# A change to a kernel

A Trainium2 kernel in Tile. Each change is traced through the code before it is run; then its result is given, and at the end why.

## The inputs

From the reference program:

~~~python
D_MODEL = 1024
BATCH = 1
SEQ = 1024
DEPTH = 1
HD = 64
QBLK = 128
A_GROUPS = 3
A_HEADS = 8
A_PATTERNS = ((128, 1), (512, 4), (2048, 16))
A_QKV_W = A_GROUPS * A_HEADS * HD
BRANCH_W = A_HEADS * HD
B_HEADS = 8
B_KV = 2
NSA_CMP_BLK = 32
NSA_CMP_STRIDE = 16
NSA_CMP_HIDDEN = 256
NSA_SEL_BLK = 64
NSA_N_SEL = 16
NSA_WINDOW = 512
C_HEADS = 8
C_KV = 2
C_WINDOW = 128
N_BRANCH = 3
DEEPNORM_ALPHA = (2 * DEPTH) ** 0.25
DEEPNORM_BETA = (8 * DEPTH) ** -0.25
LN_EPS = 1e-5
NEG = -1e30
FORCE_SCORE = 1e4
ATTN_SCALE = HD ** -0.5
IN_WIDTHS = (A_QKV_W, A_QKV_W, A_QKV_W, BRANCH_W,
             B_HEADS * HD, B_KV * HD, B_KV * HD, B_KV * HD, B_KV * HD, B_KV * HD, B_KV * HD,
             BRANCH_W, B_HEADS * 3,
             C_HEADS * HD, C_KV * HD, C_KV * HD, BRANCH_W,
             N_BRANCH * D_MODEL)
IN_COLS = sum(IN_WIDTHS)
kernel_name = "hybrid_dilated_nsa_swa_gated_deepnorm"
_drawn_inputs = setup_inputs
def setup_inputs(seed: int = 0) -> dict:
    key = jax.random.key(seed)
    ks = jax.random.split(key, 11)
    x = jax.random.normal(ks[0], (BATCH, SEQ, D_MODEL), jnp.float32)
    w_in = jax.random.normal(ks[1], (DEPTH, D_MODEL, IN_COLS), jnp.float32) * D_MODEL ** -0.5
    b_in = 0.02 * jax.random.normal(ks[2], (DEPTH, IN_COLS), jnp.float32)
    w_cmp1 = jax.random.normal(ks[3], (DEPTH, 2, NSA_CMP_BLK * HD, NSA_CMP_HIDDEN), jnp.float32) * (NSA_CMP_BLK * HD) ** -0.5
    w_cmp2 = jax.random.normal(ks[4], (DEPTH, 2, NSA_CMP_HIDDEN, HD), jnp.float32) * NSA_CMP_HIDDEN ** -0.5
    cmp_pos = 0.02 * jax.random.normal(ks[5], (DEPTH, 2, NSA_CMP_BLK, HD), jnp.float32)
    sinks = 0.5 * jax.random.normal(ks[6], (DEPTH, C_HEADS), jnp.float32)
    w_branch = jax.random.normal(ks[7], (DEPTH, N_BRANCH, BRANCH_W, D_MODEL), jnp.float32) * (BRANCH_W ** -0.5 * DEEPNORM_BETA)
    w_out = jax.random.normal(ks[8], (DEPTH, D_MODEL, D_MODEL), jnp.float32) * (D_MODEL ** -0.5 * DEEPNORM_BETA)
    ln_g = 1.0 + 0.02 * jax.random.normal(ks[9], (DEPTH, D_MODEL), jnp.float32)
    ln_b = 0.02 * jax.random.normal(ks[10], (DEPTH, D_MODEL), jnp.float32)
    return {"x": x, "w_in": w_in, "b_in": b_in, "w_cmp1": w_cmp1, "w_cmp2": w_cmp2,
            "cmp_pos": cmp_pos, "sinks": sinks, "w_branch": w_branch, "w_out": w_out,
            "ln_g": ln_g, "ln_b": ln_b}
def setup_inputs(seed=0):
    import zlib
    import numpy as np
    out = dict(_drawn_inputs(seed))
    spreads = {}
    factors = {'b_in': 8.0, 'cmp_pos': 64.0, 'sinks': 23.617, 'ln_g': 8.107, 'ln_b': 8.315}
    for name, (base, spread) in spreads.items():
        noise = np.random.default_rng([zlib.crc32(name.encode()), seed]).standard_normal(out[name].shape)
        drawn = base * np.exp(spread * noise) if base else spread * noise
        out[name] = __import__('jax').numpy.asarray(drawn.astype(out[name].dtype))
    for name, factor in factors.items():
        out[name] = (out[name] * factor).astype(out[name].dtype)
    return out
~~~

## The kernel

This version passes the check below. Parts that the changes do not touch are left out, as marked.

~~~python
from contextlib import ExitStack
import numpy as np
import concourse.bass as bass
import concourse.tile as tile
from concourse import mybir
from concourse._compat import with_exitstack
F32 = mybir.dt.float32
F32R = mybir.dt.float32r
AF = mybir.ActivationFunctionType
OP = mybir.AluOpType
PSUM = bass.MemoryType.PSUM
P = 128
S = 1024
D = 1024
KT = 8
NB = 8
BIG = 1.0e30
INIT = 3.0e38
ALPHA = 2.0 ** 0.25
EPS = 1e-5
SEL_W, CMP_W = 1024, 120
TILES = {}
# ... lines 23 to 41 left out
NT = _n
def _columns():
# ... lines 44 to 46 left out
    at = dict(zip(names, np.concatenate([[0], np.cumsum(w)[:-1]])))
    cols = np.zeros((NT, P), np.int64)
    i = np.arange(P)
    for key, n in TILES.items():
# ... lines 51 to 56 left out
        elif key[0] == "mg":
            cols[n] = at["mg"] + 1024 * key[1] + 128 * key[2] + i
        else:
            cols[n] = at[key[0]] + np.where(i < 64, 64 * key[1] + i, 64 * (key[1] + 4) + i - 64)
    return cols, at["bgate"] + np.arange(24)
def _constants():
    f = np.float32
    p = np.arange(P)[:, None]
    u = np.arange(SEL_W)[None, :]
    d = p + 896 - u
    sel = np.where(d >= 0, d, BIG).astype(f)
    v = np.arange(P)[None, :]
    far = np.where(v > p, p + 512 - v, BIG).astype(f)
    u = np.arange(CMP_W)[None, :]
    d = p - 16 * (u - 56) - 31
    cmp_ = np.where(d >= 0, d, BIG).astype(f)
    i, r = p % 32, p // 32
    v = np.arange(256)[None, :]
    d = i + 224 - v
    g1 = np.where((d >= 0) & (d <= 128), 4 * d, BIG).astype(f)
    g2 = np.where((d >= 0) & (d <= 512) & (d % 4 == 0), 4 * d, BIG).astype(f)
    d = 4 * i + r + 128 - v
    g0 = np.where((d >= 0) & (d <= 128), d, BIG).astype(f)
    d = p + 128 - v
    c = np.where((d >= 0) & (d <= 127), d, BIG).astype(f)
    ident = np.eye(P, dtype=f)
    rows = (p >= 31).astype(f)
    summ = ((np.arange(P)[:, None] % 32) == np.arange(24)[None, :]).astype(f)
    return np.concatenate([ident, rows, summ, sel, far, cmp_, g1, g2, g0, c], axis=1)
C_ID, C_ROW, C_SUM, C_SEL = 0, 128, 129, 153
C_A = C_SEL + SEL_W + P + CMP_W
C_C = C_A + 768
C_ALL = C_C + 256
B_STRIP = SEL_W + P + CMP_W
NG, NH, NE, NPS = 23, 30, 6, 4
LAG_MID, LAG_BACK = 3.0, 1.5
NWOP = 18
AHEAD = 2
NPR = 3
C_FIRST, B_FIRST = (0, 0), (5, 3)
A_FILL = {(0, 0): 1, (0, 2): 2, (0, 3): 3, (0, 4): 3, (0, 5): 1, (0, 6): 1, (0, 7): 1, (3, 5): 1}
TAP = None
def tap(name, ap):
    if TAP is not None:
        TAP(name, ap)
@with_exitstack
def trunk(ctx: ExitStack, tc: tile.TileContext, xt, x, w, wg, bt, bg, w1, w2, pos, sinks, wbr, wout,
          lng, lnb, const, out):
    nc = tc.nc
    a_slope = [float(2.0 ** (-8.0 * (i + 1) / 24)) for i in range(24)]
    b_slope = [float(2.0 ** -(i + 1)) for i in range(8)]
    cpool = ctx.enter_context(tc.tile_pool(name="cpool", bufs=1))
    dpsum = tc.tile_pool(name="psum", bufs=8, space=PSUM)
    psum = dpsum.__enter__()
    dram = ctx.enter_context(tc.tile_pool(name="dram", bufs=1, space=bass.MemoryType.DRAM))
    ident = cpool.tile([P, P], F32, name="ident")
    btile = cpool.tile([P, NT], F32, name="btile")
    sink = cpool.tile([P, 8], F32, name="sink")
    nsink = cpool.tile([P, 8], F32, name="nsink")
    gts = cpool.tile([P, 8, 24], F32, name="gts")
    rowm = cpool.tile([P, 1], F32, name="rowm")
    ydram = {}
    hdram = {}
    def load(dst, src):
        nc.sync.dma_start(out=dst, in_=src)
    def store(dst, src):
        nc.sync.dma_start(out=dst, in_=src)
    free = {"act": 0.0, "dve": 0.0, "pool": 0.0, "now": 0.0}
    def busy(e, us):
        free[e] = max(free[e], free["now"]) + us
    def pick(**us):
        e = min(us, key=lambda k: max(free[k], free["now"]) + us[k])
        busy(e, us[e])
        return e
    def width(ap):
        return int(np.prod(ap.shape[1:])) / 1000.0
    def evac_copy(o, i):
        n = width(i)
        if pick(act=0.05 + 0.84 * n, dve=0.07 + 1.04 * n) == "act":
            nc.scalar.copy(o, i)
        else:
            nc.vector.tensor_copy(o, i)
    def high(o, i):
        n = width(i)
        if pick(act=0.1 + 0.84 * n, dve=0.07 + 0.53 * n) == "act":
            nc.scalar.copy(o, i)
        else:
            nc.vector.tensor_copy(o, i)
    def combine(op, o, a, b):
        n = width(a)
        e = nc.gpsimd if pick(dve=0.07 + 1.04 * n, pool=0.1 + 2.2 * n) == "pool" else nc.vector
        e.tensor_tensor(o, a, b, op=op)
    def split(o_hi, o_lo, i):
        high(o_hi, i)
        combine(OP.subtract, o_lo, i, o_hi.bitcast(F32))
    def mm3(ps, hi, lo, mh, ml, first, last):
        n = len(mh)
        for k in range(n):
            h, l = hi[:, k * P:(k + 1) * P], lo[:, k * P:(k + 1) * P]
            nc.tensor.matmul(ps, h, mh[k], start=(first and k == 0), stop=False, skip_group_check=True)
            nc.tensor.matmul(ps, h, ml[k], start=False, stop=False, skip_group_check=True)
            nc.tensor.matmul(ps, l, mh[k], start=False, stop=(last and k == n - 1), skip_group_check=True)
    XOPS = ("b21", "t4", "b22", "t3", "t1", "t2", "b11")
    dpool = tc.tile_pool(name="dpool", bufs=2)
    dp = dpool.__enter__()
    xh, xl = {}, {}
    for o in XOPS:
        xh[o] = [dp.tile([P, 512], F32R, name=f"xh_{o}{j}", bufs=1) for j in range(4)]
        xl[o] = [dp.tile([P, 512], F32R, name=f"xl_{o}{j}", bufs=1) for j in range(4)]
    wgt = dp.tile([P, KT, 32], F32, tag="raw", name="wgt", bufs=2)
    load(wgt, wg)
    gsum = [psum.tile([P, 512], F32, tag="ps", name=f"gs{h}") for h in range(2)]
    for j in range(4):
        r1 = dp.tile([P, S], F32, tag="out", name=f"xr1{j}", bufs=5)
        r2 = dp.tile([P, S], F32, tag="out", name=f"xr2{j}", bufs=5)
        load(r1, xt[j])
        load(r2, xt[4 + j])
        for k, r in ((j, r1), (4 + j, r2)):
            for h in range(2):
                g = k % 4
                nc.tensor.matmul(gsum[h][32 * g:32 * g + 32], wgt[:, k], r[:, h * 512:(h + 1) * 512],
                                 start=(k < 4), stop=(k >= 4), skip_group_check=True, tile_position=(0, 32 * g))
        v = {"b11": r1[:, :512], "b21": r2[:, :512], "b22": r2[:, 512:]}
        b12 = r1[:, 512:]
        for o in ("t1", "t2", "t3", "t4"):
            v[o] = dp.tile([P, 512], F32, tag="st", name=f"x{o}{j}", bufs=4)
        def xsplit(o, j=j, v=v):
            nc.scalar.copy(xh[o][j], v[o])
            nc.vector.tensor_sub(xl[o][j], v[o], xh[o][j].bitcast(F32))
        xsplit("b11")
        nc.gpsimd.tensor_sub(v["t1"], b12, v["b11"])
        nc.gpsimd.tensor_sub(v["t2"], v["b22"], v["t1"])
        xsplit("t2")
        xsplit("t1")
        xsplit("b21")
        nc.gpsimd.tensor_sub(v["t3"], v["b22"], b12)
        nc.gpsimd.tensor_sub(v["t4"], v["b21"], v["t2"])
        xsplit("t3")
        xsplit("b22")
        xsplit("t4")
    load(btile, bt)
    def small_setup():
        load(ident, const[:, C_ID:C_ID + P])
        load(rowm, const[:, C_ROW:C_ROW + 1])
        load(sink, sinks.to_broadcast([P, 8]))
        nc.vector.tensor_scalar(nsink, sink, -1.0, None, op0=OP.mult)
    def gates_b():
        selm = dp.tile([P, 24], F32, tag="sel", name="selm", bufs=1)
        load(selm, const[:, C_SUM:C_SUM + 24])
        bgb = dp.tile([P, 24], F32, tag="sel2", name="bgb", bufs=1)
        load(bgb, bg.to_broadcast([P, 24]))
        gx = dp.tile([P, S], F32, tag="out", name="gx", bufs=5)
        for h in range(2):
            nc.scalar.copy(gx[:, h * 512:(h + 1) * 512], gsum[h])
        gp = psum.tile([P, 8, 24], F32, tag="ps", name="gp")
        for b in range(8):
            nc.tensor.matmul(gp[:, b], gx[:, b * P:(b + 1) * P], selm, start=(b == 0), stop=(b == 7),
                             skip_group_check=True)
        nc.vector.tensor_tensor(gts, gp, bgb[:, None, :].to_broadcast([P, 8, 24]), op=OP.add)
        nc.scalar.activation(gts, gts, AF.Tanh, scale=0.5)
        nc.vector.tensor_scalar(gts, gts, 0.5, 0.5, op0=OP.mult, op1=OP.add)
        nc.vector.tensor_scalar(gts[:, 0, 0:24:3], gts[:, 0, 0:24:3], rowm, None, op0=OP.mult)
    def stack(key, o):
        hi = [dp.tile([P, S], F32R, tag="out", name="hi", bufs=5) for s in range(2)]
        half_ = [(slice(0, 64), slice(64, 128)), (slice(64, 128), slice(0, 64))]
        if key[0] == "aq":
            def view(t):
                return t.rearrange("p (b i r) -> p b r i", b=8, r=4)
# ... lines 225 to 229 left out
        if key[0] in ("bq", "cq"):
            for s, (t, (a, b)) in enumerate(zip(hi, half_)):
                c = -0.125 / b_slope[key[1] + 4 * s]
                nc.scalar.mul(t[a], o[a], c)
                nc.vector.scalar_tensor_tensor(t[b], o[a], c, t[a].bitcast(F32), op0=OP.mult, op1=OP.subtract)
            return hi
        lo = [o.bitcast(F32R), dp.tile([P, S], F32R, tag="out", name="lo", bufs=5)]
# ... lines 237 to 244 left out
    def dense_pair(k1, k2, queue):
        n1, n2 = TILES[k1], TILES[k2]
        raw = dp.tile([P, 2, 1024], F32, tag="raw", name=f"w{n1}", bufs=2)
# ... lines 248 to 256 left out
        for o in ("s1", "s2", "s3", "s4"):
            v[o] = dp.tile([P, 512], F32, tag="st", name=f"{o}_{n1}", bufs=4)
        hi, lo = {}, {}
        def split(o):
            hi[o] = dp.tile([P, 512], F32R, tag="wop", name=f"h{o}_{n1}", bufs=NWOP)
            lo[o] = dp.tile([P, 512], F32R, tag="wop", name=f"l{o}_{n1}", bufs=NWOP)
            nc.scalar.copy(hi[o], v[o])
            nc.gpsimd.tensor_sub(lo[o], v[o], hi[o].bitcast(F32))
# ... lines 265 to 271 left out
        ps = [psum.tile([P, 512], F32, tag="ps", name=f"dn{n1}_{i}") for i in range(5)]
        tm = {o: dp.tile([P, 512], F32, tag="tm", name=f"{o}{n1}", bufs=6) for o in ("c1", "c2", "c5", "c3")}
        def prod(i, a, b, first, last):
            mm3(ps[i], hi[a], lo[a], xh[b], xl[b], first, last)
        o1 = dp.tile([P, S], F32, tag="out", name=f"o{n1}", bufs=5)
        o2 = dp.tile([P, S], F32, tag="out", name=f"o{n2}", bufs=5)
        def half(o, h, key, src):
            r = fold(key)
            if r > 1:
                return (o.rearrange("p (r c) -> p c r", r=r)[:, h * 512 // r:(h + 1) * 512 // r],
                        src.rearrange("p (c r) -> p c r", r=r))
            return o[:, h * 512:(h + 1) * 512], src
        prod(0, "a11", "b11", True, True)
        nc.scalar.copy(tm["c1"], ps[0])
        prod(1, "s2", "t2", True, True)
        nc.vector.tensor_add(tm["c2"], ps[1], tm["c1"])
        prod(2, "s1", "t1", True, True)
        nc.scalar.activation(tm["c5"], ps[2], AF.Identity, bias=b2, scale=1.0)
        prod(0, "a12", "b21", False, True)
        d, e = half(o1, 0, k1, ps[0])
        nc.scalar.activation(d, e, AF.Identity, bias=b1, scale=1.0)
        prod(3, "s3", "t3", True, True)
        nc.vector.tensor_add(tm["c3"], ps[3], tm["c2"])
        d, e = half(o2, 1, k2, tm["c3"])
        nc.gpsimd.tensor_add(d, e, half(o2, 1, k2, tm["c5"])[1])
        prod(2, "s4", "b22", False, True)
        d, e = half(o1, 1, k1, ps[2])
        nc.vector.scalar_tensor_tensor(d, e, b1, half(o1, 1, k1, tm["c2"])[1], op0=OP.add, op1=OP.add)
        prod(4, "a22", "t4", True, True)
        d, e = half(o2, 0, k2, ps[4])
        nc.vector.scalar_tensor_tensor(d, e, b2, half(o2, 0, k2, tm["c3"])[1], op0=OP.add, op1=OP.add)
        for k, o in ((k1, o1), (k2, o2)):
            if k[0] in ("bq", "cq") or k in ("bsk", "bwk", "ck") or k[0] in ("aq", "ak") and k[2] == 0:
                parts = stack(k, o)
                hdram[k] = [dram.tile([P, S], F32, name=f"h{TILES[k]}_{i}") for i in range(len(parts))]
# ... lines 307 to 309 left out
            if k[0] == "av" or k in ("bsv", "bwv", "cv"):
                v_ = dp.tile([P, 8, P], F32, tag="out", name="vt", bufs=5)
                to_tokens(o, v_)
                o = v_.rearrange("p a b -> p (a b)")
            elif k[0] == "mg":
                nc.scalar.activation(o, o, AF.Tanh, scale=0.5)
            elif k[0] in ("ag", "bg", "cg"):
                t_ = dp.tile([P, S], F32, tag="out", name="gt", bufs=5)
                nc.scalar.activation(t_, o, AF.Tanh, scale=0.5)
                nc.vector.scalar_tensor_tensor(t_, t_, 1.0, o, op0=OP.add, op1=OP.mult)
                o = t_
            hdram[k] = dram.tile([P, S], F32, name=f"h{TILES[k]}")
            queue.dma_start(out=hdram[k], in_=o)
    def fold(key):
        if key in ("bck", "bcv"):
            return 2
        return 4 if key[0] in ("aq", "ak", "av") and key[2] > 0 else 1
    def to_tokens(vt, v):
        for h in range(2):
            tp = psum.tile([P, 4, P], F32, tag="ps", name="tv")
            for j in range(4):
                nc.tensor.transpose(tp[:, j], vt[:, (4 * h + j) * P:(4 * h + j + 1) * P], ident)
            evac_copy(v[:, 4 * h:4 * h + 4], tp)
    kc = [cpool.tile([P, 64], F32R, name=f"kc{i}") for i in range(4)]
    vc = cpool.tile([63, 2, 64], F32, name="vc")
    btq = cpool.tile([P, NT], F32, name="btq")
    nc.vector.tensor_scalar(btq, btile, -0.125, None, op0=OP.mult)
    pairs = [(("mg", 0, 0), ("mg", 0, 1)), (("cq", 0), ("cq", 1)), (("cq", 2), ("cq", 3)), ("ck", "cv")]
    for p in (0, 2):
        for g in range(3):
            pairs += [((t, p, g), (t, p + 1, g)) for t in ("aq", "ak", "av")]
    pairs += [("bck", "bcv"), ("bsk", "bwk"), ("bsv", "bwv"), (("bq", 0), ("bq", 1)), (("bq", 2), ("bq", 3))]
    for br in "abc":
        pairs += [((br + "g", p), (br + "g", p + 1)) for p in (0, 2)]
    for b in range(3):
        pairs += [(("mg", b, d), ("mg", b, d + 1)) for d in range(0, 8, 2) if b or d]
    for i, (k1, k2) in enumerate(reversed(pairs)):
        dense_pair(k1, k2, nc.gpsimd if i == len(pairs) - 1 else nc.sync)
        if i == 0:
            small_setup()
# ... lines 350 to 354 left out
    def pool(name, **kw):
        pools[name] = tc.tile_pool(name=name, reuse_waits="tile", **kw)
        return pools[name].__enter__()
    def close(name):
        pools.pop(name).__exit__(None, None, None)
    psum = pool("apsum", bufs=2, space=PSUM)
    ap = pool("ab", bufs=2)
    def slot(name, dt=F32, shape=(P, 1024)):
        return ap.tile(list(shape), dt, tag="g", name=name, bufs=NG)
    def hslot(name, dt=F32, shape=(P, 512)):
        return ap.tile(list(shape), dt, tag="h", name=name, bufs=NH)
    def etile(n, name, i):
        return ap.tile([P, n], F32, tag=f"e{i}", name=name, bufs=NE)
    def small(n, tag):
        return ap.tile([P, n], F32, tag=tag, name=tag, bufs=8)
    def ps_s(shape, name):
        return psum.tile(shape, F32, tag="s", name=name, bufs=NPS)
    def ps_t(shape, name):
        return psum.tile(shape, F32, tag="tr", name=name, bufs=NPR)
    def ps_v(name):
        return psum.tile([P, 4, P], F32, tag="pv", name=name, bufs=8 - NPS - NPR)
    waiting = {"mid": [], "back": []}
    def drain(stage, left):
        q = waiting[stage]
        while q and sum(u[0] for u in q[1:]) >= left:
            u = q.pop(0)
            u[1 if stage == "mid" else 2]()
            if stage == "mid":
                waiting["back"].append(u)
                drain("back", LAG_BACK)
    def unit(us, front, mid, back):
        free["now"] += us
        front()
        waiting["mid"].append([us, mid, back])
        drain("mid", LAG_MID)
    def flush(n=0):
        while waiting["mid"] or waiting["back"]:
            q = waiting["mid" if waiting["mid"] else "back"]
            u = q.pop(0)
            if q is waiting["mid"]:
                u[1]()
                waiting["back"].append(u)
            else:
                u[2]()
            filled(n)
    def softmin(e, ps, strip, init, m, scale=1.0):
        busy("dve", 0.08 + 1.04 * width(e))
        nc.vector.tensor_tensor_reduce(e, ps, strip, scale, init, OP.add, OP.min, m)
    def expo(e, m, den):
        busy("act", 0.28 + 0.84 * width(e))
        nc.scalar.activation(e, e, AF.Exp, bias=m, scale=-1.0, accum_out=den)
    def scale_by(e, c):
        n = width(e)
        to = pick(dve=0.13 + 0.53 * n, pool=0.15 + 2.2 * n, act=0.19 + 0.84 * n)
        if to == "pool":
            nc.gpsimd.tensor_mul(e, e, c.to_broadcast(list(e.shape)))
        elif to == "dve":
            nc.vector.tensor_scalar(e, e, c, None, op0=OP.mult)
        else:
            nc.scalar.activation(e, e, AF.Copy, scale=c)
    def gated(key, pv, gate, cols, view=lambda t: t):
        n = cols.stop - cols.start
        h, c = divmod(cols.start, 512)
        y = hslot("y", shape=(P, n))
        busy("dve", 0.07 + 1.04 * n / 1000)
        nc.vector.tensor_mul(view(y), pv, view(gate))
        if (key, h) not in ydram:
            ydram[key, h] = dram.tile([P, 512], F32, name="y_%s%d_%d" % (*key, h))
        nc.gpsimd.dma_start(out=ydram[key, h][:, c:c + n], in_=y)
    def fetch(key, t):
        load(t if len(t.shape) == 2 else t.rearrange("p a b -> p (a b)"), hdram[key])
        return t
    def branch_steps(br, out_tile, halves=(0, 1), ahead=AHEAD):
        bi = "abc".index(br)
        yh, yl, wt = {}, {}, {}
        def prepare(h, d):
            if d == 0:
                for p in range(4):
                    yr = hslot(f"yr{br}{p}")
                    load(yr, ydram[(br, p), h])
                    yh[h, p] = hslot(f"yh{br}{p}", F32R)
                    yl[h, p] = hslot(f"yl{br}{p}", F32R)
                    split(yh[h, p], yl[h, p], yr)
            raw = hslot(f"wr{br}{d}")
            hi = hslot(f"wh{br}{d}", F32R)
            lo = hslot(f"wl{br}{d}", F32R)
            load(raw, wbr[bi, d])
            split(hi, lo, raw)
            th = hslot(f"th{br}{d}")
            load(th, hdram["mg", bi, d][:, h * 512:(h + 1) * 512])
            wt[h, d] = hi, lo, th
        def step(h, d):
            hi, lo, th = wt[h, d]
            ps = psum.tile([P, 512], F32, tag="s", name="dbr", bufs=NPS)
            mm3(ps, hi, lo, [yh[h, p] for p in range(4)], [yl[h, p] for p in range(4)], True, True)
            m = hslot(f"m{br}{d}")
            busy("dve", 0.6)
            nc.vector.scalar_tensor_tensor(m, th, 1.0, ps, op0=OP.add, op1=OP.mult)
            out_tile(h, d, m)
        todo = [(h, d) for h in halves for d in range(8)]
        steps = [(0, lambda: [prepare(*hd) for hd in todo[:ahead]])]
        for i, hd in enumerate(todo):
            steps.append((2.6, lambda i=i, hd=hd: ([prepare(*x) for x in todo[i + ahead:i + ahead + 1]], step(*hd))))
        return steps
    mdram = {}
    def merge_first(h, d, m):
        mdram[h, d] = dram.tile([P, 512], F32, name=f"m1_{h}{d}")
        store(mdram[h, d], m)
    def merge_add(h, d, m):
        t = hslot(f"ma{d}")
        load(t, mdram[h, d])
        combine(OP.add, m, m, t)
    def merge_next(h, d, m):
        merge_add(h, d, m)
        mdram[h, d] = dram.tile([P, 512], F32, name=f"m2_{h}{d}")
        store(mdram[h, d], m)
    fill = []
    def filled(n=1):
        for _ in range(n):
            if fill:
                us, step = fill.pop(0)
                step()
                free["now"] += us
                for q in waiting.values():
                    if q:
                        q[-1][0] += us
    def compress_steps(which):
        w1s, d = {}, {}
        def tmp(name):
            return hslot(f"{name}{which}")
        def loads():
            h = hdram["bck" if which == 0 else "bcv"]
            d["k2"] = [tmp(f"k2{s}") for s in range(2)]
            for s in range(2):
                for o in range(2):
                    load(d["k2"][s][64 * o:64 * o + 64], h[64 * s:64 * s + 64, 512 * o:512 * o + 512])
            d["pt"] = ap.tile([P, 16], F32, tag="pos", name=f"pos{which}", bufs=2)
            load(d["pt"], pos[which])
            for c in range(4):
                chunk(c)
        def chunk(c):
            w1s[c] = hslot(f"w1_{which}{c}", shape=(P, 2, 256))
            load(w1s[c], w1[which, c])
        def first(c):
            if c == 0:
                d["ph"] = ps_s([P, 256], f"ph{which}")
            if c + 4 < 8:
                chunk(c + 4)
            st = hslot("cst", shape=(P, 2, 128))
            for s in range(2):
                src = d["k2"][s][:, 2 * c:2 * c + 8 * 62 + 2]
                for j in range(2):
                    nc.vector.tensor_scalar(st[:, j, 63 * s:63 * s + 63], src[:, j:j + 8 * 62 + 1:8],
                                            d["pt"][:, 2 * c + j:2 * c + j + 1], None, op0=OP.add)
            for j in range(2):
                nc.tensor.matmul(d["ph"][:126], st[:, j, :126], w1s[c][:, j], start=(c == 0 and j == 0),
                                 stop=(c == 7 and j == 1))
        def gelu():
            x1, x2, th = [tmp(n)[:126, :256] for n in ("cx", "cx2", "cth")]
            nc.scalar.copy(x1, d["ph"][:126])
            nc.vector.tensor_mul(x2, x1, x1)
            nc.vector.tensor_scalar(x2, x2, 0.044715, 1.0, op0=OP.mult, op1=OP.add)
            nc.vector.tensor_mul(x2, x2, x1)
            nc.scalar.activation(th, x2, AF.Tanh, scale=float(np.sqrt(2.0 / np.pi)))
            nc.vector.scalar_tensor_tensor(x1, th, 1.0, x1, op0=OP.add, op1=OP.mult)
            d["x1"] = x1
            d["wt"] = tmp("cw2")[:, :128].rearrange("p (a b) -> p a b", a=2)
            load(d["wt"], w2[which])
        def turn():
            tp = ps_t([P, 2, 126], "xtp")
            for c in range(2):
                nc.tensor.transpose(tp[:, c], d["x1"][:, c * P:(c + 1) * P], ident[:126, :126])
            d["hT"] = tmp("chT")[:, :252].rearrange("p (a b) -> p a b", a=2)
            nc.vector.tensor_copy(d["hT"], tp)
        def second_k():
            hT, wt = d["hT"], d["wt"]
            po = ps_t([P, 64], "pkc")
            for s in range(2):
                for c in range(2):
                    nc.tensor.matmul(po[64 * s:64 * s + 64, :63], wt[:, c], hT[:, c, 63 * s:63 * s + 63],
                                     start=(c == 0), stop=(c == 1), skip_group_check=True)
            t = tmp("kct")[:, :64]
            nc.vector.memset(t, 0.0)
            nc.vector.tensor_scalar(t[:, :63], po[:, :63], 0.5, None, op0=OP.mult)
            for s in range(2):
                a, b = slice(64 * s, 64 * s + 64), slice(64 - 64 * s, 128 - 64 * s)
                for c in (a, b):
                    nc.vector.tensor_copy(kc[s][c], t[a])
                    nc.vector.tensor_sub(kc[2 + s][c], t[a], kc[s][a].bitcast(F32))
        def second_v():
            hT, wt = d["hT"], d["wt"]
            po = ps_t([63, 2, 64], "pvc")
            for s in range(2):
                for c in range(2):
                    nc.tensor.matmul(po[:, s], hT[:, c, 63 * s:63 * s + 63], wt[:, c],
                                     start=(c == 0 and s == 0), stop=(c == 1), skip_group_check=True)
            nc.vector.tensor_scalar(vc, po, 0.5, None, op0=OP.mult)
        return [(0, loads)] + [(1.0, lambda c=c: first(c)) for c in range(8)] + [
            (0, gelu), (0.3, turn), (0.3, second_v if which else second_k)]
    def a_load(p):
        t = {g: [fetch((x, p, g), slot(f"{x}{p}{g}")) for x in ("aq", "ak")] for g in (1, 2)}
        t[0] = [a_near(p, 0)]
        for g in range(3):
            t[g].append(fetch(("av", p, g), slot(f"av{p}{g}", shape=(P, 8, P))))
        return t
    def a_near(p, h):
        ts = [hslot(f"a0_{p}{h}{i}") for i in range(6)]
        for t, src in zip(ts, hdram["aq", p, 0] + hdram["ak", p, 0]):
            load(t, src[:, h * 512:(h + 1) * 512])
        return [t.bitcast(F32R) for t in ts]
    def a_attention(p, t):
        strips = []
        for s in range(2):
            st = slot(f"ast{p}{s}", shape=(P, 768))
            h = 2 * p + s
            for i, g in enumerate((1, 2, 0)):
                nc.vector.tensor_scalar(st[:, 256 * i:256 * i + 256],
                                        con_a[:, 256 * i:256 * i + 256],
                                        a_slope[8 * g + h], None, op0=OP.mult)
            strips.append(st)
        u_, st = fetch(("ag", p), slot(f"ag{p}")), {}
        for b in range(NB):
            if b == 2:
                t[0].insert(1, a_near(p, 1))
            unit(1.6 + 0.1 * b, *a_unit(p, b, t, strips, u_, st))
            filled(A_FILL.get((p, b), 0))
    def a_unit(p, b, t, strips, gate, st):
        v0, (q1, k1, v1), (q2, k2, v2) = t[0][-1], t[1], t[2]
        v1, v2 = [v.rearrange("p (r c) d -> p r c d", r=4) for v in (v1, v2)]
        gb, bl = divmod(b, 4)
        nch = gb + 1
        wid = 32 * (b + 1)
        n0 = 256 if b else 128
        npad = nch * P
        n1 = 2 * nch
# ... lines 590 to 668 left out
    def stacked(key, s, h):
        t = hslot(f"{key[0]}{key[1]}{s}{h}")
        load(t, hdram[key][s][:, h * 512:(h + 1) * 512])
        return t.bitcast(F32R)
    def keys(key, first=None):
        n = 64 if first else 0
        ts = [slot(f"{key}{i}", shape=(P, 1024 + n)) for i in range(4)]
        for i, t in enumerate(ts):
            load(t[:, n:n + 1024], hdram[key][i])
            if first:
                nc.vector.tensor_copy(t[:, :n].bitcast(F32R), first[i])
        return [t.bitcast(F32R) for t in ts]
    def values(key):
        return fetch(key, slot(key, shape=(P, 8, P)))
    def scores(pss, qs, ks, b, c0, n):
        bl = slice(b % 4 * P, b % 4 * P + P)
        for s in range(2):
            for i in range(2):
                nc.tensor.matmul(pss[s], qs[s][:, bl], ks[2 * i + s][:, c0:c0 + n], start=(i == 0), stop=(i == 1))
    def halves(br, us, unit_of, first):
        for h in range(2):
            if (br, h) == ("b", 1):
                fill.extend(first_b)
            for pp in range(2):
                ps = (2 * pp, 2 * pp + 1)
                qs, gates = {}, {}
                for p in ps:
                    qs[p] = [stacked((br + "q", p), 0, h)]
                    gates[p] = hslot(f"{br}g{p}{h}")
                    qs[p].append(stacked((br + "q", p), 1, h))
                for p in ps:
                    load(gates[p], hdram[br + "g", p][:, h * 512:(h + 1) * 512])
                state = {}
                for b in range(4 * h, 4 * h + 4):
                    for p in ps:
                        n, i = 16, 8 * pp + 2 * (b % 4) + p % 2
                        if br == "c":
                            n, i = 32, 16 * h + i
                        if i >= first[h]:
                            filled(-(-len(fill) // (n - i)))
                        unit(us(b), *unit_of(p, b, qs[p], gates, state))
    def turned(state, b, s, c, w):
        g = c // w
        if (b, s, g) not in state:
            state[b, s, g] = (slot if w == 4 else hslot)("pt", shape=(P, w, 2, P))
        return state[b, s, g]
    def products(state, b, p, vs, w, br, gates):
        if p % 2 == 0:
            return
        if b % 2 == 0:
            state["pv"] = ps_v("pv").rearrange("p (q b) n -> p q b n", q=2)
        pv = state["pv"]
        for j, (v, n) in enumerate(vs):
            for s in range(2):
                nc.tensor.matmul(pv[64 * s:64 * s + 64, :, b % 2], v[s], state[b, s, j // w][:n, j % w],
                                 start=(j == 0), stop=(j == len(vs) - 1), skip_group_check=True)
        if b % 2 == 1:
            c = b % 4 // 2 * 256
            for i in range(2):
                q = p - 1 + i
                gated((br, q), pv[:, i].rearrange("p b n -> p (b n)"), gates[q][:, c:c + 256],
                      slice((b - 1) * P, (b + 1) * P))
    def b_unit(p, b, qs, gates, state):
        nsel = (b + 1) * P
        near = min(b + 1, 4) * P
        far = P if b >= 4 else 0
        tot = near + far + 64
        so, co = 896 - 128 * b, P + 56 - 8 * b
# ... lines 737 to 739 left out
        def front():
            mn = [small(3, "mn") for s in range(2)]
            for s in range(2):
                u["e1"].append(etile(nsel, "be1", 0))
                u["e2"].append(etile(tot, "be2", 1))
            sl = [b_slope[p + 4 * s] for s in range(2)]
            for c, c1 in zip(cut, cut[1:]):
                ps = [ps_s([P, 512], "bs1") for s in range(2)]
                scores([x[:, :c1 - c] for x in ps], qs, kse, b, c, c1 - c)
                for s in range(2):
# ... lines 750 to 754 left out
                    softmin(u["e1"][s][:, i - 64:c1 - 64], ps[s][:, i - c:c1 - c], con_b[:, so + i - 64:so + c1 - 64],
                            mn[s][:, 1:2] if c else INIT, mn[s][:, 1:2], sl[s])
            ps = [ps_s([P, 512], "bs2") for s in range(2)]
            scores([x[:, :near] for x in ps], qs, kwi, b, (b + 1) * P - near, near)
# ... lines 759 to 777 left out
        def mid():
            nfar = (near + far) // P
            for s in range(2):
                e1, e2 = u["e1"][s], u["e2"][s]
                units = [(e1, j, P) for j in range(b + 1)] + [(e2, j, P) for j in range(nfar)] + [(e2, nfar, 64)]
                for u0 in range(0, len(units), 4):
                    us = units[u0:u0 + 4]
                    tp = ps_t([P, 4, P], "btp")
                    for j, (e, k, n) in enumerate(us):
                        nc.tensor.transpose(tp[:n, j], e[:, k * P:k * P + n], ident)
                    pt = turned(state, b, s, u0, 4)[:, :, p % 2]
                    nf = sum(n == P for _, _, n in us)
                    if nf:
                        evac_copy(pt[:, :nf], tp[:, :nf])
                    if nf < len(us):
                        evac_copy(pt[:64, nf], tp[:64, nf])
        def back():
            vs = [vse[:, j] for j in range(b + 1)]
            vs += [vwi[:, b + 1 - near // P + j] for j in range(near // P)]
            vs += [vwi[:, b - 4]] if far else []
            vs = [([v[:, :64], v[:, 64:]], P) for v in vs] + [([vc[:, 0], vc[:, 1]], 63)]
            products(state, b, p, vs, 4, "b", gates)
        return front, mid, back
    def c_unit(p, b, qs, gates, state):
        n = 256 if b else 128
        nk = n // P
        u = {}
        def front():
            mn, den, rc = small(2, "mn"), small(2, "den"), small(2, "rc")
            ps = [ps_s([P, 256], "cs") for s in range(2)]
            u["e"] = [etile(257, "ce", s) for s in range(2)]
            scores([x[:, :n] for x in ps], qs, kc_, b, (b + 1) * P - n, n)
            for s in range(2):
                h = p + 4 * s
                nc.gpsimd.tensor_copy(u["e"][s][:, n:n + 1], nsink[:, h:h + 1])
                softmin(u["e"][s][:, :n], ps[s][:, :n], con_c[:, 256 - n:256], nsink[:, h:h + 1], mn[:, s:s + 1],
                        b_slope[h])
                expo(u["e"][s][:, :n + 1], mn[:, s:s + 1], den[:, s:s + 1])
            nc.vector.reciprocal(rc, den)
            for s in range(2):
                scale_by(u["e"][s][:, :n], rc[:, s:s + 1])
        def mid():
            tp = ps_t([P, 2, 2, P], "ctp")
            for s in range(2):
                for j in range(nk):
                    nc.tensor.transpose(tp[:, s, j], u["e"][s][:, j * P:(j + 1) * P], ident)
            for s in range(2):
                evac_copy(turned(state, b, s, 0, 2)[:, :nk, p % 2], tp[:, s, :nk])
        def back():
            vs = [vcc[:, b + 1 - nk + j] for j in range(nk)]
            products(state, b, p, [([v[:, :64], v[:, 64:]], P) for v in vs], 2, "c", gates)
        return front, mid, back
    wo, ms = [], {}
    def out_weights():
        for k in range(KT):
            w, hi, lo = slot(f"wo{k}"), slot(f"woh{k}", F32R), slot(f"wol{k}", F32R)
            load(w, wout[k])
            split(hi, lo, w)
            wo.append((hi, lo))
    def merged(h, d, m):
        ms[h, d] = hslot(f"mh{h}{d}", F32R), hslot(f"ml{h}{d}", F32R)
        split(*ms[h, d], m)
    def merge_last(h, d, m):
        merge_add(h, d, m)
        merged(h, d, m)
    def block_out(b):
        h, cm = b // 4, slice(b % 4 * P, b % 4 * P + P)
        c = slice(b * P, (b + 1) * P)
        xr, sq = etile(1024, f"xres{b}", 0), etile(1024, f"sq{b}", 0)
        load(xr, x[c, :])
        nc.scalar.mul(xr, xr, ALPHA)
        mu, v_ = small(5, "mu"), small(4, "vv")
        for i in range(2):
            ch = slice(i * 512, (i + 1) * 512)
            ps = ps_s([P, 512], "do")
            for k in range(KT):
                (mh, ml), (hi, lo) = ms[h, k], wo[k]
                nc.tensor.matmul(ps, mh[:, cm], hi[:, ch], start=(k == 0), stop=False)
                nc.tensor.matmul(ps, mh[:, cm], lo[:, ch], start=False, stop=False)
                nc.tensor.matmul(ps, ml[:, cm], hi[:, ch], start=False, stop=(k == KT - 1))
            nc.vector.scalar_tensor_tensor(xr[:, ch], ps, 0.25, xr[:, ch], op0=OP.mult, op1=OP.add,
                                           accum_out=mu[:, i:i + 1])
        nc.vector.tensor_add(mu[:, 2:3], mu[:, 0:1], mu[:, 1:2])
        nc.vector.tensor_scalar(mu[:, 3:4], mu[:, 2:3], -1.0 / D, None, op0=OP.mult)
        nc.scalar.activation(sq, xr, AF.Square, bias=mu[:, 3:4], scale=1.0, accum_out=mu[:, 4:5])
        nc.vector.tensor_scalar(v_[:, 0:1], mu[:, 4:5], 1.0 / D, EPS, op0=OP.mult, op1=OP.add)
        nc.scalar.activation(v_[:, 1:2], v_[:, 0:1], AF.Sqrt)
        nc.vector.reciprocal(v_[:, 2:3], v_[:, 1:2])
        nc.vector.scalar_tensor_tensor(v_[:, 3:4], v_[:, 0:1], v_[:, 2:3], v_[:, 1:2], op0=OP.mult, op1=OP.add)
        nc.vector.reciprocal(v_[:, 0:1], v_[:, 3:4])
        nc.vector.tensor_scalar(v_[:, 1:2], v_[:, 0:1], 2.0, None, op0=OP.mult)
        nc.vector.tensor_scalar(xr, xr, mu[:, 3:4], v_[:, 1:2], op0=OP.add, op1=OP.mult)
        nc.vector.tensor_mul(sq, xr, gb)
        nc.gpsimd.tensor_add(sq, sq, bb)
        nc.sync.dma_start(out=out[c, :], in_=sq)
    con_a = slot("con_a", shape=(P, 768))
    load(con_a, const[:, C_A:C_A + 768])
    t = a_load(0)
    fill += compress_steps(0) + compress_steps(1)
    a_attention(0, t)
    con_c = ap.tile([P, 256], F32, name="con_c", bufs=1)
    load(con_c, const[:, C_C:C_C + 256])
    con_f = ap.tile([P, P + CMP_W], F32, name="con_f", bufs=1)
    load(con_f, const[:, C_SEL + SEL_W:C_SEL + B_STRIP])
    for p in range(1, 4):
        a_attention(p, a_load(p))
    kc_, vcc = keys("ck"), values("cv")
    fill += branch_steps("a", merge_first)
    halves("c", lambda b: 0.9, c_unit, C_FIRST)
    con_b = slot("con_b")
    load(con_b, const[:, C_SEL:C_SEL + SEL_W])
    kse, kwi = keys("bsk", kc), keys("bwk")
    vse, vwi = values("bsv"), values("bwv")
    fill += branch_steps("c", merge_next)
    first_b, last_b = branch_steps("b", merge_next, (0,)), branch_steps("b", merge_last, (1,), 2)
    halves("b", lambda b: 0.7 + 0.35 * 2 * (min(b + 1, 5) + b + 1), b_unit, B_FIRST)
    flush()
    filled(99)
    out_weights()
    gb, bb = slot("lng"), slot("lnb")
    load(gb, lng.to_broadcast([P, D]))
    load(bb, lnb.to_broadcast([P, D]))
    for d in range(8):
        m = hslot(f"m{d}")
        load(m, mdram[0, d])
        merged(0, d, m)
    for b in range(4):
        block_out(b)
    fill += last_b
    filled(99)
    for b in range(4, 8):
        block_out(b)
    close("ab")
    close("apsum")
def build(arrays):
    import concourse.bacc as bacc
    nc = bacc.Bacc("TRN2", target_bir_lowering=False, num_devices=1)
    args = [nc.dram_tensor(f"in_{n}", a.shape, mybir.dt.from_np(a.dtype), kind="ExternalInput").ap()
            for n, a in arrays.items()]
    out = nc.dram_tensor("out_0", (S, D), F32, kind="ExternalOutput").ap()
    with tile.TileContext(nc, schedule_with_timeline_sim=True) as tc:
        trunk(tc, *args, out)
    return nc
def layout(inputs):
    g = {k: np.asarray(v) for k, v in inputs.items()}
    x = np.ascontiguousarray(g["x"][0])
    cols, gate = _columns()
    w_in, b_in = g["w_in"][0], g["b_in"][0]
    perm = np.concatenate([np.where(np.arange(P) < 64, 64 * p + np.arange(P), 64 * (p + 3) + np.arange(P))
                           for p in range(4)])
    wbr = np.stack([g["w_branch"][0, 0], g["w_branch"][0, 1][perm], g["w_branch"][0, 2][perm]])
    a = {
        "xt": np.ascontiguousarray(x.T).reshape(KT, P, S),
        "x": x,
        "w": np.ascontiguousarray(w_in[:, cols].reshape(KT, P, NT, P).transpose(2, 1, 0, 3)).reshape(NT, P, KT * P),
        "wg": np.pad(w_in[:, gate].reshape(KT, P, 24).transpose(1, 0, 2), ((0, 0), (0, 0), (0, 8))),
        "bt": np.ascontiguousarray(b_in[cols].T),
        "bg": b_in[gate].reshape(1, 24),
        "w1": np.ascontiguousarray(g["w_cmp1"][0].reshape(2, 8, 2, P, 256).transpose(0, 1, 3, 2, 4)),
        "w2": np.ascontiguousarray(g["w_cmp2"][0].reshape(2, 2, P, 64).transpose(0, 2, 1, 3)),
        "pos": np.ascontiguousarray(g["cmp_pos"][0].reshape(2, 16, P).transpose(0, 2, 1)),
        "sinks": g["sinks"].reshape(1, 8),
        "wbr": np.ascontiguousarray(wbr.reshape(3, 4, P, 8, P).transpose(0, 3, 2, 1, 4)).reshape(3, 8, P, 512),
        "wout": np.ascontiguousarray(g["w_out"][0].reshape(KT, P, D)),
        "lng": g["ln_g"].reshape(1, D),
        "lnb": g["ln_b"].reshape(1, D),
        "const": _constants(),
    }
    return {k: np.ascontiguousarray(v) for k, v in a.items()}
def kernel(**inputs):
    from concourse.bass_utils import run_bass_kernel_spmd
    arrays = layout(inputs)
    nc = build(arrays)
    r = run_bass_kernel_spmd(nc, [{f"in_{n}": a for n, a in arrays.items()}], core_ids=[0])
    return np.asarray(r.results[0]["out_0"]).reshape(1, S, D)
~~~

## The check

Each version is built for the chip and then run in the instruction-level simulator with its race detector on. The run must end, and the outputs must be finite and agree with the reference within bounds. A version can fail by a data race, a semaphore race, a deadlock, NaN or inf, wrong values, a read of memory that it has not written, or a refusal by the build. The simulator fills memory that was never written with NaN and refuses most reads of bytes that still belong to an earlier tile. Tile gives a tile its slot at its first write; tiles of one tag take their slots in the order in which the code first writes them, while other ready work may be reordered; a deadlock over slots is found when the kernel is built.

## Change 1, to the kernel above

~~~diff
--- before.py
+++ after.py
@@ -95,6 +95,7 @@
 NPR = 3
 C_FIRST, B_FIRST = (0, 0), (5, 3)
 A_FILL = {(0, 0): 1, (0, 2): 2, (0, 3): 3, (0, 4): 3, (0, 5): 1, (0, 6): 1, (0, 7): 1, (3, 5): 1}
+T_FILL = ((0, 1), (0, 1), (1, 1), (1, 1))
 TAP = None
 def tap(name, ap):
     if TAP is not None:
@@ -424,7 +425,7 @@
     def fetch(key, t):
         load(t if len(t.shape) == 2 else t.rearrange("p a b -> p (a b)"), hdram[key])
         return t
-    def branch_steps(br, out_tile, halves=(0, 1), ahead=AHEAD):
+    def branch_steps(br, out_tile, halves=(0, 1), ahead=AHEAD, wide=False):
         bi = "abc".index(br)
         yh, yl, wt = {}, {}, {}
         def prepare(h, d):
@@ -432,8 +433,11 @@
                 for p in range(4):
                     yr = hslot(f"yr{br}{p}")
                     load(yr, ydram[(br, p), h])
-                    yh[h, p] = hslot(f"yh{br}{p}", F32R)
-                    yl[h, p] = hslot(f"yl{br}{p}", F32R)
+                    if wide:
+                        both = slot(f"y{br}{p}", F32R, shape=(P, 2, 512))
+                        yh[h, p], yl[h, p] = both[:, 0], both[:, 1]
+                    else:
+                        yh[h, p], yl[h, p] = hslot(f"yh{br}{p}", F32R), hslot(f"yl{br}{p}", F32R)
                     split(yh[h, p], yl[h, p], yr)
             raw = hslot(f"wr{br}{d}")
             hi = hslot(f"wh{br}{d}", F32R)
@@ -840,15 +844,16 @@
     def merge_last(h, d, m):
         merge_add(h, d, m)
         merged(h, d, m)
-    def block_out(b):
+    late = []
+    def block_out(b, n=(0, 0)):
         h, cm = b // 4, slice(b % 4 * P, b % 4 * P + P)
         c = slice(b * P, (b + 1) * P)
+        halves_ = [slice(i * 512, (i + 1) * 512) for i in range(2)]
         xr, sq = etile(1024, f"xres{b}", 0), etile(1024, f"sq{b}", 0)
         load(xr, x[c, :])
         nc.scalar.mul(xr, xr, ALPHA)
         mu, v_ = small(5, "mu"), small(4, "vv")
-        for i in range(2):
-            ch = slice(i * 512, (i + 1) * 512)
+        for i, ch in enumerate(halves_):
             ps = ps_s([P, 512], "do")
             for k in range(KT):
                 (mh, ml), (hi, lo) = ms[h, k], wo[k]
@@ -857,19 +862,23 @@
                 nc.tensor.matmul(ps, ml[:, cm], hi[:, ch], start=False, stop=(k == KT - 1))
             nc.vector.scalar_tensor_tensor(xr[:, ch], ps, 0.25, xr[:, ch], op0=OP.mult, op1=OP.add,
                                            accum_out=mu[:, i:i + 1])
+            filled(n[i])
         nc.vector.tensor_add(mu[:, 2:3], mu[:, 0:1], mu[:, 1:2])
         nc.vector.tensor_scalar(mu[:, 3:4], mu[:, 2:3], -1.0 / D, None, op0=OP.mult)
         nc.scalar.activation(sq, xr, AF.Square, bias=mu[:, 3:4], scale=1.0, accum_out=mu[:, 4:5])
+        nc.vector.scalar_tensor_tensor(xr, xr, mu[:, 3:4], gb, op0=OP.add, op1=OP.mult)
         nc.vector.tensor_scalar(v_[:, 0:1], mu[:, 4:5], 1.0 / D, EPS, op0=OP.mult, op1=OP.add)
         nc.scalar.activation(v_[:, 1:2], v_[:, 0:1], AF.Sqrt)
         nc.vector.reciprocal(v_[:, 2:3], v_[:, 1:2])
         nc.vector.scalar_tensor_tensor(v_[:, 3:4], v_[:, 0:1], v_[:, 2:3], v_[:, 1:2], op0=OP.mult, op1=OP.add)
         nc.vector.reciprocal(v_[:, 0:1], v_[:, 3:4])
         nc.vector.tensor_scalar(v_[:, 1:2], v_[:, 0:1], 2.0, None, op0=OP.mult)
-        nc.vector.tensor_scalar(xr, xr, mu[:, 3:4], v_[:, 1:2], op0=OP.add, op1=OP.mult)
-        nc.vector.tensor_mul(sq, xr, gb)
-        nc.gpsimd.tensor_add(sq, sq, bb)
-        nc.sync.dma_start(out=out[c, :], in_=sq)
+        for ch in halves_ if b == NB - 1 else [slice(0, D)]:
+            nc.vector.scalar_tensor_tensor(sq[:, ch], xr[:, ch], v_[:, 1:2], bb[:, ch], op0=OP.mult, op1=OP.add)
+            late.append((out[c, ch], sq[:, ch]))
+    def leave(n=0):
+        while len(late) > n:
+            store(*late.pop(0))
     con_a = slot("con_a", shape=(P, 768))
     load(con_a, const[:, C_A:C_A + 768])
     t = a_load(0)
@@ -889,7 +898,7 @@
     kse, kwi = keys("bsk", kc), keys("bwk")
     vse, vwi = values("bsv"), values("bwv")
     fill += branch_steps("c", merge_next)
-    first_b, last_b = branch_steps("b", merge_next, (0,)), branch_steps("b", merge_last, (1,), 2)
+    first_b, last_b = branch_steps("b", merge_next, (0,)), branch_steps("b", merge_last, (1,), 2, True)
     halves("b", lambda b: 0.7 + 0.35 * 2 * (min(b + 1, 5) + b + 1), b_unit, B_FIRST)
     flush()
     filled(99)
@@ -901,12 +910,14 @@
         m = hslot(f"m{d}")
         load(m, mdram[0, d])
         merged(0, d, m)
+    fill += last_b
     for b in range(4):
-        block_out(b)
-    fill += last_b
+        block_out(b, T_FILL[b])
     filled(99)
+    leave(1)
     for b in range(4, 8):
         block_out(b)
+        leave(0 if b == 7 else 1)
     close("ab")
     close("apsum")
 def build(arrays):
~~~

### Trace

1. The diff, hunk by hunk.
- `T_FILL`: how many fill steps run after each half of blocks 0 to 3.
- `branch_steps` gains `wide`: `yh`/`yl` become halves of one tag "g" tile `[P, 2, 512]` F32R instead of two tag "h" tiles.
- `late` list; `block_out(b, n)`; `halves_`.
- `filled(n[i])` after each half: tags "h", "g", PSUM "s".
- New `scalar_tensor_tensor` writing `xr` with `gb`.
- The final scale writes `sq` (tag "e0"); the store moves to `leave`.
- `last_b` built with `wide=True`.
- `fill += last_b` before blocks 0 to 3; `leave(1)`, then `leave` per block.

2. Arithmetic. Is the result the same? Before: `((xr+mu3)*rstd)*gb + bb`. After: `xr = (xr+mu3)*gb`, then `sq = xr*v_[:, 1:2] + bb`. The product is reordered only. The Square activation reads `xr` and is traced before the overwrite, so Tile records a write-after-read edge. `gb` and `bb` are loaded before the first `block_out`. All operands are SBUF fp32 on VectorE starting at partition 0; legal.

3. The wide tile. `[P, 2, 512]` at 4 bytes is 4096 bytes, the size of the default "g" slot `(P, 1024)`; no growth. `split` writes `both[:, 0]`, then reads it through `bitcast(F32)` and writes `both[:, 1]`; `mm3` reads each as a 512-column moving operand. Both halves are written before any read.

4. Order of fill steps. `last_b` has 9 entries: step 0 (prepare d0, d1), then i = 0..7. `T_FILL` sums to 1+1+2+2 = 6: block 0 ends with step 0, block 1 with i=0, block 2 runs i=1 and i=2, block 3 runs i=3 and i=4; `filled(99)` runs i=5..7. `ydram[("b", p), 1]` is complete after `flush()`. `mdram[1, d]` comes from the "c" steps, emptied within `halves("b", ...)`. `ms[1, k]` is read from block 4, after all nine steps. No read comes ahead of its writer.

5. Tag "g", NG = 23. The tail writes 24 tiles in `out_weights` (8 raw, 16 long-lived hi/lo), then `gb`, `bb`, then four `both` tiles. Long-lived: 16 + 2 + 4 = 22. Each raw `w` is released after its own `split`. The peak 22 fits 23 if any released slot may be taken. A strict ring would already put `wol7` (tile 23) on `wo0`'s slot and `gb` on `woh0`'s, which lives to block 7, and the passing version would deadlock; so slots come from a free pool. One slot spare.

6. Tag "e0", NE = 6: do deferred stores hold too many slots? First writes: `xr0`, `sq0`, `xr1`, `sq1`, `xr2`, `sq2`, `xr3`, `sq3`. `xr_b` is released after the last `scalar_tensor_tensor` of block b. `sq_b` for b = 0..2 is released by the store in `leave(1)`. At `sq3`: `sq0`, `sq1`, `sq2`, `xr3`, `sq3` = 5. At block 4: `sq3`, `xr4`, `sq4` plus up to three undrained = 6. Even with stores in trace order it fits. An early `load(xr4)` must follow `sq3`'s first write in tag order, so it cannot take `sq3`'s slot.

7. Stores. After block 3 `late` has 4 entries; `leave(1)` stores blocks 0..2. Blocks 4, 5, 6 each append one and store the one before. Block 7 appends two halves; `leave(0)` stores block 6 and both halves. All rows of `out` are written once, each from a fully written `sq`.

8. Tag "h", NH = 30, the tightest count. The 16 `ms[0, d]` tiles are now live during `last_b`, until block 3's i=1 matmuls.
- Step 0: `yr` four times, each freed after its split; prepare d0 leaves hi, lo, th and a transient raw; d1 likewise. Live: 16 + 6 = 22, transient 23.
- i=0: prepare d2 gives 25 (+raw 26, freed). Step 0: `m` 26; the matmul frees hi0, lo0, and the write of `m` frees th0: 23. `t` 24, freed after `combine`: 23. `mh`, `ml` 25; `m` freed: 24.
- Each step nets +2. i=1 ends at 26, i=2 at 28.
- i=3, after block 3's first half, starts at 28: `ms0` 16, `ms1` 6, weights d3 and d4 6. Prepare d5 writes raw (29), hi5 (30), then `lo5` needs slot 31, while raw5 is held, since `lo5` reads it.

9. Does `lo5` deadlock? A release must come from work that does not wait on `lo5`. Step d3's `mm3` reads hi3, lo3, `yh`, `yl`, writes a "s" PSUM tile whose predecessors in tag order are block 3's first half and earlier; none depend on `lo5`. It is on TensorE, `lo5` on VectorE or GpSimd. It runs and frees hi3 and lo3: 28. `lo5` 29, raw5 freed 28, th5 29, `m3` 30, th3 freed 29, `t` 30, freed 29, `mh3` 30, then `ml3` needs a slot while `m3` is live.

10. Recount at that point. Live: `ms0` 16, `ms1` 6, weights d4 3, weights d5 3, `m3`, `mh3` = 30. `ml3` is the 31st; this matches the net result 30 plus the transient `m`. Which release is open? Block 3's i=1 matmuls: the "do" PSUM tile follows `dbr` of step d3 in tag order, already written; NPS = 4 has slots, as `dbr` d3 was freed by `m3`. They read `ms[0, k]` and `wo`, and do not depend on `ml3`. As k advances, `ms[0, k]` are released after their last matmul. TensorE needs no stalled engine for this. Then step d4's `mm3` can also run and free hi4, lo4. `ml3` gets its slot.

11. The releases themselves need only the readers. The matmuls of block 3 i=1 are `ms0`'s last readers, so the evacuating VectorE instruction behind `ml3` is not needed. The PSUM slot for that tile needs earlier "s" tiles released: "do" i=0 of block 3 was evacuated before `filled`. The cycle does not form, provided the scheduler moves ready TensorE work ahead of a stalled write, which Tile allows. Is i=2 also tight? It starts at 26: raw 27, hi 28, lo 29, raw freed, th 29, `m` 30 or less, and hi2, lo2 are freed first; it stays within 30. From i=4 on, `ms0` is released: 8 + weights fits easily.

12. Small tags and PSUM. `mu` and `v_` have 8 buffers for 8 blocks. Each "s" tile is one bank with `start` on its first matmul; `dbr` groups are issued whole between "do" groups in separate tiles. Tile generates the semaphores.

13. Weighing. Values, reads and stores close. The only open risk is a slot deadlock on tag "h" in step i=3, where demand in trace order reaches 31 against 30, at `lo5` and at `ml3`. Both are relieved by TensorE work with no dependence on the waiting write: `mm3` of step d3, and `nc.tensor.matmul(ps, ml[:, cm], hi[:, ch], ...)` of block 3's second half. The forecast is a pass, with a deadlock found at build as the next most likely outcome.

Verdict before the run: it passes the check (chance of passing: 70 in 100).

### Result

The version passed the check.

## Why change 1 passed

A near version deadlocked:

~~~text
DeadlockException: Deadlock detected!
Tile wlb3_15665 (needed by I-15668, InstTensorTensor from kernel.py::149) is waiting for a slot of tag 'h' of pool 'ab' (bufs=30); all of that tag's slots are held by mh00_15420, mh01_15426, mh02_15432, mh03_15438, mh04_15444, mh05_15450, mh06_15456, mh07_15462, mh10_15633, ml00_15421, ml01_15427, ml02_15433, ml03_15439, ml04_15445, ml05_15451, ml06_15457, ml07_15463, ml10_15634, thb1_15562, thb2_15613, whb3_15664, wrb3_15663, yhb0_15526, yhb1_15532, yhb2_15538, yhb3_15544, ylb0_15527, ylb1_15533, ylb2_15539, ylb3_15545.
If the tiles on a line above must be live at the same time, raise bufs= for their tag or give some of them another tag.
[cut]
~~~

From that version to this one:

~~~diff
--- before.py
+++ after.py
@@ -96,5 +96,5 @@
 C_FIRST, B_FIRST = (0, 0), (5, 3)
 A_FILL = {(0, 0): 1, (0, 2): 2, (0, 3): 3, (0, 4): 3, (0, 5): 1, (0, 6): 1, (0, 7): 1, (3, 5): 1}
-T_FILL = ((0, 1), (1, 1), (1, 2), (2, 2))
+T_FILL = ((0, 1), (0, 1), (1, 1), (1, 1))
 TAP = None
 def tap(name, ap):
@@ -426,5 +426,5 @@
         load(t if len(t.shape) == 2 else t.rearrange("p a b -> p (a b)"), hdram[key])
         return t
-    def branch_steps(br, out_tile, halves=(0, 1), ahead=AHEAD):
+    def branch_steps(br, out_tile, halves=(0, 1), ahead=AHEAD, wide=False):
         bi = "abc".index(br)
         yh, yl, wt = {}, {}, {}
@@ -434,6 +434,9 @@
                     yr = hslot(f"yr{br}{p}")
                     load(yr, ydram[(br, p), h])
-                    yh[h, p] = hslot(f"yh{br}{p}", F32R)
-                    yl[h, p] = hslot(f"yl{br}{p}", F32R)
+                    if wide:
+                        both = slot(f"y{br}{p}", F32R, shape=(P, 2, 512))
+                        yh[h, p], yl[h, p] = both[:, 0], both[:, 1]
+                    else:
+                        yh[h, p], yl[h, p] = hslot(f"yh{br}{p}", F32R), hslot(f"yl{br}{p}", F32R)
                     split(yh[h, p], yl[h, p], yr)
             raw = hslot(f"wr{br}{d}")
@@ -896,5 +899,5 @@
     vse, vwi = values("bsv"), values("bwv")
     fill += branch_steps("c", merge_next)
-    first_b, last_b = branch_steps("b", merge_next, (0,)), branch_steps("b", merge_last, (1,), 2)
+    first_b, last_b = branch_steps("b", merge_next, (0,)), branch_steps("b", merge_last, (1,), 2, True)
     halves("b", lambda b: 0.7 + 0.35 * 2 * (min(b + 1, 5) + b + 1), b_unit, B_FIRST)
     flush()
~~~

The tightest place is tag "h" (`NH = 30`): `fill += last_b` now runs while the 16 `ms[0, d]` tiles are live. The passing kernel was protected by running `last_b` after blocks 0 to 3.

The message shows the rule: a tile waits for a slot of its tag, and a cycle through that wait is a build deadlock. The holders are `mh0*`/`ml0*` 16, `mh10`/`ml10` 2, `yhb*`/`ylb*` 8, `thb1`, `thb2`, `whb3`, `wrb3` 4, in all 30. `wlb3` needs `wrb3` and `whb3` live. `thb1` waits on `m`, later in tag order. `ms[0, k]` waits on block 3's matmuls, whose "s" tiles follow the `dbr` that reads `whb4`, later than `wlb3` in tag order.

`both = slot(f"y{br}{p}", F32R, shape=(P, 2, 512))` with `wide=True` moves those 8 to four "g" slots (22 of 23), so the same point holds 22. Demand reaches 31 only in step d=3. There `mm3` frees two slots for `wlb5`, and `T_FILL`'s `(1, 1)` puts block 3's second half directly after, releasing `ms[0, k]` for the low half of `ms[1, 3]`. By count, the new `T_FILL` without `wide` reaches 31 at the same tile (not run).

On a chip. No chip run of this version is shown, and a pass in the simulator leaves that open.

The trace in hindsight. Steps 8 to 11 decided it; their counts (22, 24, 26, 28, then 31 twice) recount correctly, and both releases come from TensorE work independent of the waiting write. Step 3's "Both halves are written before any read" is false: the subtract in `split` reads `both[:, 0]` to write `both[:, 1]`; it holds for `mm3` alone. Step 1 named the move of `yh` and `yl` from tag "h" to tag "g", but the trace never gave its size, 8 tiles of "h". Step 5 inferred the free pool and step 11 assumed reordering; the pass agrees with both, and the near message lists `thb1` and `thb2` without their weight tiles, so those matmuls had run ahead. The deadlock doubt of step 13 is settled for this build.

To carry over. When fill steps are moved earlier so that they overlap long-lived tiles of the same tag, count that tag's live tiles write by write against `bufs`. Where demand exceeds it, check that the releasing reader, including its place in the PSUM tag's write order, does not depend on the waiting tile.
